# A change to a kernel

A Trainium2 kernel in Tile for eight cores. Each change is traced through the code before it is run; then its result is given, and at the end why.

## The reference

~~~python
import jax, jax.numpy as jnp
from jax import lax
import numpy as np
D_MODEL = 1024
BATCH = 1
SEQ = 2048
DEPTH = 1
HEAD_DIM = 64
N_HEADS = D_MODEL // HEAD_DIM
N_HEADS_A = N_HEADS // 2
N_KV_A = N_HEADS_A // 4
N_HEADS_B = N_HEADS - N_HEADS_A
N_KV_B = N_HEADS_B // 4
D_FF = 4 * D_MODEL
GRID_W = 64
BLOCK = 128
WINDOW = 128
N_BUCKETS = 32
MAX_DISTANCE = 128
ROPE_THETA = 10000.0
EPS = 1e-6
NEG_INF = -1e30
IN_WIDTHS = (N_HEADS_A * HEAD_DIM, N_KV_A * HEAD_DIM, N_KV_A * HEAD_DIM,
             N_HEADS_B * HEAD_DIM, N_KV_B * HEAD_DIM, N_KV_B * HEAD_DIM)
IN_TOTAL = sum(IN_WIDTHS)
kernel_name = "hybrid_axial_global_window_sink_encoder"
def rmsnorm(x, g):
    xf = x.astype(jnp.float32)
    y = xf * lax.rsqrt(jnp.mean(xf * xf, axis=-1, keepdims=True) + EPS)
    return (y * g.astype(jnp.float32)).astype(x.dtype)
def _rope_half(x, ang):
    cos = jnp.cos(ang).astype(x.dtype)
    sin = jnp.sin(ang).astype(x.dtype)
    x1, x2 = jnp.split(x, 2, axis=-1)
    return jnp.concatenate([x1 * cos - x2 * sin, x2 * cos + x1 * sin], axis=-1)
def axial_rope(x, row, col):
    half = HEAD_DIM // 2
    nf = half // 2
    freqs = ROPE_THETA ** (-jnp.arange(nf, dtype=jnp.float32) / nf)
    ang_r = row.astype(jnp.float32)[:, None] * freqs[None, :]
    ang_c = col.astype(jnp.float32)[:, None] * freqs[None, :]
    return jnp.concatenate([_rope_half(x[..., :half], ang_r),
                            _rope_half(x[..., half:], ang_c)], axis=-1)
def t5_bucket(rel):
    nb = N_BUCKETS // 2
    ret = (rel > 0).astype(jnp.int32) * nb
    n = jnp.abs(rel)
    max_exact = nb // 2
    nf = jnp.maximum(n, 1).astype(jnp.float32)
    large = max_exact + (jnp.log(nf / max_exact) / np.float32(np.log(MAX_DISTANCE / max_exact))
                         * (nb - max_exact)).astype(jnp.int32)
    large = jnp.minimum(large, nb - 1)
    return ret + jnp.where(n < max_exact, n, large)
def global_axial_gqa(q, k, v, gq, gk):
    bsz, s_len = q.shape[0], q.shape[1]
    rows = s_len // GRID_W
    row = jnp.repeat(jnp.arange(rows, dtype=jnp.int32), GRID_W)
    col = jnp.tile(jnp.arange(GRID_W, dtype=jnp.int32), rows)
    q = rmsnorm(q, gq).transpose(0, 2, 1, 3)
    k = rmsnorm(k, gk).transpose(0, 2, 1, 3)
    v = v.transpose(0, 2, 1, 3)
    q = axial_rope(q, row, col)
    k = axial_rope(k, row, col)
    grp = N_HEADS_A // N_KV_A
    nblk = s_len // BLOCK
    qb = jnp.moveaxis(q.reshape(bsz, N_KV_A, grp, nblk, BLOCK, HEAD_DIM), 3, 0)
    scale = HEAD_DIM ** -0.5
    def one_block(qblk):
        s = jnp.einsum('bkgqd,bksd->bkgqs', qblk, k).astype(jnp.float32) * scale
        p = jax.nn.softmax(s, axis=-1).astype(v.dtype)
        return jnp.einsum('bkgqs,bksd->bkgqd', p, v)
    o = lax.map(one_block, qb)
    return o.transpose(1, 0, 4, 2, 3, 5).reshape(bsz, s_len, N_HEADS_A * HEAD_DIM)
def window_sink_gqa(q, k, v, sink, rel_table):
    bsz, s_len = q.shape[0], q.shape[1]
    grp = N_HEADS_B // N_KV_B
    nblk = s_len // BLOCK
    span = 3 * BLOCK
    qb = jnp.moveaxis(q.transpose(0, 2, 1, 3).reshape(bsz, N_KV_B, grp, nblk, BLOCK, HEAD_DIM), 3, 0)
    pad = ((0, 0), (0, 0), (BLOCK, BLOCK), (0, 0))
    kp = jnp.pad(k.transpose(0, 2, 1, 3), pad)
    vp = jnp.pad(v.transpose(0, 2, 1, 3), pad)
    a = jnp.arange(BLOCK, dtype=jnp.int32)
    c = jnp.arange(span, dtype=jnp.int32)
    rel = c[None, :] - BLOCK - a[:, None]
    band = jnp.abs(rel) <= WINDOW
    bias = rel_table[t5_bucket(rel)]
    bias = bias.transpose(2, 0, 1).reshape(N_KV_B, grp, BLOCK, span).astype(jnp.float32)
    sink_l = sink.reshape(N_KV_B, grp, 1).astype(jnp.float32)
    scale = HEAD_DIM ** -0.5
    def one_block(args):
        qblk, n = args
        start = n * BLOCK
        kblk = lax.dynamic_slice_in_dim(kp, start, span, axis=2)
        vblk = lax.dynamic_slice_in_dim(vp, start, span, axis=2)
        kpos = start - BLOCK + c
        valid = band & ((kpos >= 0) & (kpos < s_len))[None, :]
        s = jnp.einsum('bkgqd,bksd->bkgqs', qblk, kblk).astype(jnp.float32) * scale + bias
        s = jnp.where(valid, s, NEG_INF)
        m = jnp.maximum(jnp.max(s, axis=-1), sink_l)
        p = jnp.exp(s - m[..., None])
        denom = jnp.sum(p, axis=-1) + jnp.exp(sink_l - m)
        w = (p / denom[..., None]).astype(vblk.dtype)
        return jnp.einsum('bkgqs,bksd->bkgqd', w, vblk)
    o = lax.map(one_block, (qb, jnp.arange(nblk, dtype=jnp.int32)))
    return o.transpose(1, 0, 4, 2, 3, 5).reshape(bsz, s_len, N_HEADS_B * HEAD_DIM)
def setup_float32(seed: int = 0) -> dict:
    key = jax.random.key(0)
    ks = jax.random.split(key, 16)
    f32 = jnp.float32
    def gain(k, shape):
        return 1.0 + 0.02 * jax.random.normal(k, shape, f32)
    return {
        "x": jax.random.normal(ks[0], (BATCH, SEQ, D_MODEL), f32),
        "w_in": jax.random.normal(ks[1], (DEPTH, D_MODEL, IN_TOTAL), f32) * D_MODEL ** -0.5,
        "w_o": jax.random.normal(ks[2], (DEPTH, D_MODEL, D_MODEL), f32) * D_MODEL ** -0.5,
        "g_pre_mix": gain(ks[3], (DEPTH, D_MODEL)),
        "g_post_mix": gain(ks[4], (DEPTH, D_MODEL)),
        "q_norm_a": gain(ks[5], (DEPTH, HEAD_DIM)),
        "k_norm_a": gain(ks[6], (DEPTH, HEAD_DIM)),
        "sink_b": 0.5 * jax.random.normal(ks[7], (DEPTH, N_HEADS_B), f32),
        "rel_bias": 0.5 * jax.random.normal(ks[8], (N_BUCKETS, N_HEADS_B), f32),
        "g_pre_ffn": gain(ks[9], (DEPTH, D_MODEL)),
        "w_ffn_up": jax.random.normal(ks[10], (DEPTH, D_MODEL, D_FF), f32) * D_MODEL ** -0.5,
        "w_ffn_down": jax.random.normal(ks[11], (DEPTH, D_FF, D_MODEL), f32) * D_FF ** -0.5,
        "g_post_ffn": gain(ks[12], (DEPTH, D_MODEL)),
    }
def reference_float32(x, w_in, w_o, g_pre_mix, g_post_mix, q_norm_a, k_norm_a, sink_b, rel_bias,
              g_pre_ffn, w_ffn_up, w_ffn_down, g_post_ffn):
    bsz, s_len, _ = x.shape
    split_idx = [int(i) for i in np.cumsum(IN_WIDTHS)[:-1]]
    for l in range(DEPTH):
        h = rmsnorm(x, g_pre_mix[l])
        proj = h @ w_in[l]
        qa, ka, va, qb, kb, vb = jnp.split(proj, split_idx, axis=-1)
        qa = qa.reshape(bsz, s_len, N_HEADS_A, HEAD_DIM)
        ka = ka.reshape(bsz, s_len, N_KV_A, HEAD_DIM)
        va = va.reshape(bsz, s_len, N_KV_A, HEAD_DIM)
        qb = qb.reshape(bsz, s_len, N_HEADS_B, HEAD_DIM)
        kb = kb.reshape(bsz, s_len, N_KV_B, HEAD_DIM)
        vb = vb.reshape(bsz, s_len, N_KV_B, HEAD_DIM)
        out_a = global_axial_gqa(qa, ka, va, q_norm_a[l], k_norm_a[l])
        out_b = window_sink_gqa(qb, kb, vb, sink_b[l], rel_bias)
        mix = jnp.concatenate([out_a, out_b], axis=-1) @ w_o[l]
        x = x + rmsnorm(mix, g_post_mix[l])
        h = rmsnorm(x, g_pre_ffn[l])
        u = jax.nn.relu(h @ w_ffn_up[l])
        f = (u * u) @ w_ffn_down[l]
        x = x + rmsnorm(f, g_post_ffn[l])
    return x
_drawn_inputs = setup_float32
def setup_float32(seed=0):
    import zlib
    import numpy as np
    out = dict(_drawn_inputs(seed))
    spreads = {}
    factors = {'g_post_mix': 10.369,
     'q_norm_a': 8.0,
     'k_norm_a': 8.0,
     'sink_b': 64.0,
     'g_pre_ffn': 37.899,
     'g_post_ffn': 59.894}
    for name, (base, spread) in spreads.items():
        noise = np.random.default_rng([zlib.crc32(name.encode()), seed]).standard_normal(out[name].shape)
        drawn = base * np.exp(spread * noise) if base else spread * noise
        out[name] = __import__('jax').numpy.asarray(drawn.astype(out[name].dtype))
    for name, factor in factors.items():
        out[name] = (out[name] * factor).astype(out[name].dtype)
    return out
def setup_inputs():
    return {k: jnp.asarray(v).astype(jnp.bfloat16) for k, v in setup_float32(0).items()}
def reference(**inputs):
    out = reference_float32(**{k: v.astype(jnp.float32) for k, v in inputs.items()})
    return jax.tree.map(lambda v: v.astype(jnp.bfloat16), out)
~~~

## The kernel

This version passes the check below.

~~~python
import numpy as np
import ml_dtypes
import concourse.bass as bass
import concourse.tile as tile
from concourse import mybir
from concourse.libnrt import PhysicalAddress
from concourse.replica_groups import get_dma_mask_from_physical, logical_to_physical_core_id
F32 = mybir.dt.float32
BF = mybir.dt.bfloat16
FH = mybir.dt.float16
AF = mybir.ActivationFunctionType
OP = mybir.AluOpType
AX = mybir.AxisListType
GROUPS = [list(range(8))]
EPS = 1e-6
NEG = -1e30
KSC = 256.0
TWO_KSC = float(np.array([KSC, KSC], np.float16).view(np.float32)[0])
WD_FREE = 2
def input_shard_spec():
    return {"x": (None, ("core_a", "core_b", "hbm"), None)}
def _rope_tables():
    freqs = 10000.0 ** (-np.arange(16, dtype=np.float64) / 16)
    s = np.arange(2048)
    ar = (s // 64)[:, None] * freqs[None, :]
    ac = (s % 64)[:, None] * freqs[None, :]
    c = np.concatenate([np.cos(ar), np.cos(ar), np.cos(ac), np.cos(ac)], 1)
    sn = np.concatenate([-np.sin(ar), np.sin(ar), -np.sin(ac), np.sin(ac)], 1)
    return np.stack([c, sn], 1).astype(np.float32)
def _bucket_onehot():
    e = np.zeros((33, 512), np.float32)
    i = np.arange(512)
    rel = i - 255
    n = np.abs(rel)
    nf = np.maximum(n, 1).astype(np.float32)
    large = 8 + (np.log(nf / np.float32(8)) / np.float32(np.log(16.0)) * 8).astype(np.int32)
    large = np.minimum(large, 15)
    b = (rel > 0) * 16 + np.where(n < 8, n, large)
    inb = n <= 128
    e[b[inb], i[inb]] = 1.0
    e[32, ~inb] = NEG
    return np.ascontiguousarray(e[:, ::-1]).astype(ml_dtypes.bfloat16)
def _edge_masks():
    m = np.zeros((8, 128, 2), np.float32)
    m[0, :, 0] = NEG
    m[7, :, 1] = NEG
    return m
KB = 1024
def kernel(tc, ins, outs):
    nc = tc.nc
    V, A, G, T, SY = nc.vector, nc.scalar, nc.gpsimd, nc.tensor, nc.sync
    out = outs[0]
    rope_d = nc.inline_tensor(_rope_tables(), name="rope_tab")
    oneh_d = nc.inline_tensor(_bucket_onehot(), name="bucket_oh")
    edge_d = nc.inline_tensor(_edge_masks(), name="edge_mask")
    vt_d = nc.dram_tensor("vt_scratch", [8, 512], BF)
    pid = nc.gpsimd.partition_id()
    with tc.sbuf_pool(name="pers", bufs=1) as pp, \
            tc.psum_pool(name="ps_s", bufs=1) as pss, \
            tc.psum_pool(name="ps_t", bufs=3) as pst, \
            tc.psum_pool(name="ps_v", bufs=1) as psv, \
            tc.sbuf_pool(name="work", bufs=2) as wk, \
            tc.sbuf_pool(name="map", bufs=1) as xp:
        cursor = [0]
        def xt(shape, dt, name, bufs=1, at=None):
            size = int(np.prod(shape[1:])) * (4 if dt == F32 else 2)
            size = (size + 31) // 32 * 32
            if at is None:
                at = cursor[0]
                cursor[0] += size * bufs
            return xp.tile(shape, dt, name=name, offset=at, bufs=bufs)
        turn = [0]
        def stile(slot=None):
            if slot is None:
                slot = turn[0]
                turn[0] = 1 - slot
            return pss.tile([128, 2, 512], F32, name=f"s{slot}", tag=f"s{slot}")
        def ttile(shape, dt=F32, name="t"):
            return pst.tile(shape, dt, name=name, tag="st")
        A.preload_act_table_set("natural_log_exp_and_others")
        x = pp.tile([128, 2, 1024], BF, name="x")
        idh = pp.tile([128, 128], FH, name="idh")
        idb = pp.tile([128, 128], BF, name="idb")
        flip = pp.tile([128, 128], BF, name="flip")
        idm = pp.tile([128, 128], BF, name="idm")
        gpm = pp.tile([128, 1024], BF, name="gpm")
        gff = pp.tile([128, 1024], BF, name="gff")
        gpf = pp.tile([128, 1024], BF, name="gpf")
        snk = pp.tile([128, 8], BF, name="snk")
        snkp = pp.tile([128, 4, 2], F32, name="snkp")
        nsnkp = pp.tile([128, 4, 2], F32, name="nsnkp")
        two = pp.tile([128, 1], F32, name="two")
        eps = pp.tile([128, 1], F32, name="eps")
        x1 = [pp.tile([128, 1024], F32, name=f"x1_{t}") for t in range(2)]
        u2 = [pp.tile([128, 32, 128], BF, name=f"u2_{t}") for t in range(2)]
        h2T = [pp.tile([128, 8, 128], BF, name=f"h2T_{t}") for t in range(2)]
        evA = xt([128, 8, 772], FH, "evA")
        QA0 = [xt([128, 4, 128], FH, f"QA0_{t}") for t in range(2)]
        QA1 = [xt([128, 4, 128], FH, f"QA1_{t}") for t in range(2)]
        Qb = [xt([128, 4, 128], BF, f"Qb_{t}") for t in range(2)]
        Mx = [xt([128, 4, 128], BF, f"Mx_{t}") for t in range(2)]
        stgB = xt([128, 2, 2, 128], BF, "stgB")
        hal = [xt([128, 2, 128], BF, f"hal{i}") for i in range(2)]
        BT = xt([128, 8, 5, 128], BF, "BT")
        att = [xt([128, 1024], BF, f"att_{t}") for t in range(2)]
        wo = xt([128, 8, 1024], BF, "wo")
        pbase = cursor[0]
        cursor[0] += 5 * KB + 3 * KB + 3 * KB
        ATT_END = cursor[0]
        def ptile(name="p"):
            return xp.tile([128, 512], BF, name=name, offset=pbase, bufs=5, tag="p")
        def petile(name="pe"):
            return xp.tile([128, 2, 384], BF, name=name, offset=pbase + 5 * KB, bufs=2, tag="pe")
        def pTtile(name="pT"):
            return xp.tile([128, 2, 3, 128], BF, name=name, offset=pbase + 8 * KB, bufs=2, tag="pT")
        win = xt([128, 8, 1536], BF, "win")
        xT = [xt([128, 8, 128], FH, f"xT{t}") for t in range(2)]
        g8 = xt([8, 128], BF, "g8")
        g8T = xt([128, 8], F32, "g8T")
        dg = [xt([128, 128], FH, f"dg{t}") for t in range(2)]
        stgV = xt([128, 260], FH, "stgV")
        stgK = xt([128, 256], FH, "stgK")
        rope = xt([128, 2, 2, 64], F32, "rope")
        gq = xt([128, 64], BF, "gq")
        gk = xt([128, 64], BF, "gk")
        gqs = xt([128, 64], BF, "gqs")
        gks = xt([128, 64], BF, "gks")
        edge = xt([128, 2], F32, "edge")
        oneh = xt([33, 512], BF, "oneh")
        taug = xt([33, 8], BF, "taug")
        taup = xt([33, 8], BF, "taup")
        vts = xt([8, 512], BF, "vts")
        warm = xt([128, 512], BF, "warm")
        junk = xt([128, 2, 1024], BF, "junk")
        CQ = xt([128, 2, 64], F32, "CQ")
        SQ = xt([128, 2, 8, 64], F32, "SQ")
        CK = xt([128, 2, 64], F32, "CK")
        SK = xt([128, 2, 2, 64], F32, "SK")
        kr = xt([128, 2, 128], FH, "kr")
        kvb = xt([128, 2, 256], BF, "kvb")
        qbr = xt([128, 2, 4, 2, 64], BF, "qbr")
        qr = xt([128, 2, 4, 2, 64], FH, "qr")
        q1 = xt([128, 512], F32, "q1")
        sqf = xt([128, 2, 512], F32, "sqf")
        raf = xt([128, 2, 512], F32, "raf")
        rbf = xt([128, 2, 512], F32, "rbf")
        sqk = xt([128, 2, 128], F32, "sqk")
        rak = xt([128, 2, 128], F32, "rak")
        rbk = xt([128, 2, 128], F32, "rbk")
        ss = xt([128, 2], F32, "ss")
        rx = xt([128, 2], F32, "rx")
        EARLY_END = cursor[0]
        EN = mybir.EngineType
        order = tc.manual_schedule(engines={EN.PE, EN.Pool, EN.DVE, EN.Activation, EN.SP})
        order.__enter__()
        xin = ins["x"][0].rearrange("(t p) d -> p t d", p=128)
        wv = ins["w_in"][0].rearrange("(k p) f -> p k f", p=128)
        SY.dma_start(out=x[:, 0, :], in_=xin[:, 0, :])
        SY.dma_start(out=g8[:], in_=ins["g_pre_mix"][0].rearrange("(k p) -> k p", p=128))
        SY.dma_start(out=x[:, 1, :], in_=xin[:, 1, :])
        SY.dma_start(out=taug[0:32, :], in_=ins["rel_bias"][:, :])
        SY.dma_start(out=oneh[:], in_=oneh_d[:, :])
        for k in (0, 4):
            SY.dma_start(out=win[:, k:k + 4, 0:256], in_=wv[:, k:k + 4, 512:768])
        SY.dma_start(out=gk[:], in_=ins["k_norm_a"][0].partition_broadcast(128))
        SY.dma_start(out=gq[:], in_=ins["q_norm_a"][0].partition_broadcast(128))
        SY.dma_start(out=win[:, :, 512:1024], in_=wv[:, :, 0:512])
        SY.dma_start(out=win[:, :, 256:512], in_=wv[:, :, 1280:1536])
        def make_ident(dst, base, step, fill=1.0):
            G.memset(dst[:], 0.0)
            G.affine_select(out=dst[:], in_=dst[:], compare_op=OP.not_equal, fill=fill,
                            base=base, pattern=[[step, 128]], channel_multiplier=1)
        make_ident(idh, 0, -1)
        make_ident(idb, 0, -1)
        V.memset(warm[:], 0.0)
        V.memset(eps[:], EPS)
        V.memset(taug[32:33, :], 1.0)
        V.memset(two[:].bitcast(FH), KSC)
        A.copy(evA[64:128, :, 0:256].bitcast(F32), two[64:128].unsqueeze(2).to_broadcast([64, 8, 128]))
        V.memset(evA[0:64, :, 256:512].bitcast(F32), TWO_KSC)
        V.memset(stgV[:].bitcast(BF), 1.0)
        G.dma_start(out=rope[:], in_=rope_d[bass.ds(pid * 256, 256), :, :].rearrange("(t p) a d -> p t a d", p=128))
        G.dma_start(out=edge[:], in_=edge_d[bass.ds(pid, 1), :, :].rearrange("o p a -> (o p) a"))
        G.dma_start(out=snk[:], in_=ins["sink_b"][0].partition_broadcast(128))
        make_ident(flip, -127, 1)
        def clear(t):
            G.memset(QA0[t][64:128], 0.0)
            G.memset(QA1[t][0:64], 0.0)
            G.memset(Mx[t][:], 0.0)
        def warm_up(n):
            wps = ttile([128, 512], name="wps")
            for i in range(n):
                T.matmul(wps[:], lhsT=warm[:, 0:128], rhs=warm[:], start=True, stop=True)
        def rstd(dst, ssq, n):
            A.activation(dst, ssq, AF.Ln, bias=eps[:], scale=1.0 / n)
            A.activation(dst, dst, AF.Exp, scale=-0.5)
        exch = tc.collective(replica_groups=GROUPS, shared_outs=[hal[0][:], hal[1][:], evA[:]], sems=3)
        cc = exch.__enter__()
        G.tensor_copy(taup[:].rearrange("k (g s) -> k g s", s=2), taug[:].rearrange("k (s g) -> k g s", s=2))
        warm_up(8)
        A.activation(junk[:, 0], x[:, 0, :], AF.Square, accum_out=ss[:, 0:1])
        V.scalar_tensor_tensor(out=junk[:, 1], in0=x[:, 1, :], scalar=1.0, in1=x[:, 1, :], op0=OP.mult, op1=OP.mult,
                               accum_out=ss[:, 1:2])
        pg = ttile([128, 8], BF, name="pg")
        T.transpose(pg[:], g8[:], idb[0:8, 0:8])
        warm_up(3)
        for t in range(2):
            rstd(rx[:, t:t + 1], ss[:, t:t + 1], 1024)
            V.tensor_scalar(dg[t][:], idh[:], rx[:, t:t + 1], None, OP.mult)
        V.tensor_copy(g8T[:], pg[:])
        def bias_rows():
            pvt = ttile([8, 512])
            T.matmul(pvt[:], lhsT=taup[:], rhs=oneh[:], start=True, stop=True)
            A.copy(vts[:], pvt[:])
            SY.dma_start(out=vt_d[:, :], in_=vts[:])
            SY.dma_start(out=win[:, 0:4, 1024:1536], in_=wv[:, 0:4, 768:1280])
        def load_bias(E, h):
            return (E.dma_start(out=BT[:, h:h + 4, 1:3, :],
                                in_=bass.AP(vt_d, h * 512 + 1, [[1, 128], [512, 4], [1, 256]])),
                    E.dma_start(out=BT[:, h:h + 4, 4, :],
                                in_=bass.AP(vt_d, h * 512 + 257, [[1, 128], [512, 4], [1, 128]])))
        for t in range(2):
            for hf in range(2):
                pt = ttile([128, 4, 128])
                for k in range(4):
                    kk = hf * 4 + k
                    T.matmul(pt[:, k, :], lhsT=x[:, t, kk * 128:(kk + 1) * 128], rhs=dg[t][:], start=True, stop=True)
                V.tensor_tensor(xT[t][:, hf * 4:hf * 4 + 4, :], pt[:],
                                g8T[:, hf * 4:hf * 4 + 4].unsqueeze(2).to_broadcast([128, 4, 128]), OP.mult)
            if t == 0:
                bias_rows()
        def proj(ps, c0, w):
            for t, k in [(t, k) for t in range(2) for k in range(8)]:
                T.matmul(ps[:, t, 0:w], lhsT=xT[t][:, k, :], rhs=win[:, k, c0:c0 + w], start=k == 0, stop=k == 7)
        def proj1(ps, t, c0, ks):
            for k in ks:
                T.matmul(ps, lhsT=xT[t][:, k, :], rhs=win[:, k, c0:c0 + 512], start=k == 0, stop=k == 7)
        def swap_g(dst, g):
            for b in range(2):
                G.tensor_copy(dst[:].rearrange("p (a b c) -> p a b c", b=2, c=16)[:, :, b, :],
                              g[:].rearrange("p (a b c) -> p a b c", b=2, c=16)[:, :, 1 - b, :])
        swap_g(gks, gk)
        G.tensor_tensor(CK[:], rope[:, :, 0, :], gk[:].unsqueeze(1).to_broadcast([128, 2, 64]), OP.mult)
        for h in range(2):
            G.tensor_tensor(SK[:, :, h, :], rope[:, :, 1, :], gks[:].unsqueeze(1).to_broadcast([128, 2, 64]), OP.mult)
        swap_g(gqs, gq)
        G.tensor_scalar_mul(gq[:], gq[:], 0.125)
        G.tensor_scalar_mul(gqs[:], gqs[:], 0.125)
        G.tensor_tensor(CQ[:], rope[:, :, 0, :], gq[:].unsqueeze(1).to_broadcast([128, 2, 64]), OP.mult)
        def sin_q(t):
            G.tensor_tensor(SQ[:, t], rope[:, t, 1, :].unsqueeze(1).to_broadcast([128, 8, 64]),
                            gqs[:].unsqueeze(1).to_broadcast([128, 8, 64]), OP.mult)
        sin_q(0)
        pka = ttile([128, 2, 128])
        proj(pka, 0, 128)
        A.activation(sqk[:], pka[:], AF.Square)
        warm_up(2)
        psq0 = psv.tile([128, 512], F32, name="psq0", tag="pv")
        proj1(psq0[:], 0, 512, range(8))
        ms = wk.tile([128, 4], F32, name="msk")
        V.tensor_reduce(ms[:], sqk[:].rearrange("p t (h d) -> p (t h) d", d=64), AX.X, OP.add)
        rsk = wk.tile([128, 4], F32, name="rsk")
        rstd(rsk[:], ms[:], 64)
        V.tensor_tensor(rak[:].rearrange("p t (h d) -> p t h d", d=64), pka[:].rearrange("p t (h d) -> p t h d", d=64),
                        CK[:].unsqueeze(2).to_broadcast([128, 2, 2, 64]), OP.mult)
        for b in range(2):
            V.tensor_tensor(rbk[:].rearrange("p t (g b c) -> p t g b c", b=2, c=16)[:, :, :, b, :],
                            pka[:].rearrange("p t (g b c) -> p t g b c", b=2, c=16)[:, :, :, 1 - b, :],
                            SK[:].rearrange("p t h (a b c) -> p t (h a) b c", b=2, c=16)[:, :, :, b, :], OP.mult)
        V.tensor_tensor(rak[:], rak[:], rbk[:], OP.add)
        V.tensor_tensor(kr[:].rearrange("p t (h d) -> p (t h) d", d=64), rak[:].rearrange("p t (h d) -> p (t h) d", d=64),
                        rsk[:].unsqueeze(2).to_broadcast([128, 4, 64]), OP.mult)
        pk = ttile([128, 2, 128], FH)
        for t in range(2):
            T.transpose(pk[:, t, :], kr[:, t, :], idh[:])
        staged = A.copy(stgK[:], pk[:].rearrange("p t c -> p (t c)"))
        A.activation(sqf[:, 0], psq0[:], AF.Square)
        iA = 0
        for s in range(2):
            lo = s * 64
            iA += cc.remote_dma_broadcast_einops(evA[lo:lo + 64, :, s * 256:(s + 1) * 256], stgK[lo:lo + 64],
                                                 remote_sem=cc.sems[1], repeat="R p f -> S p R f")
        def after(inst, dep):
            tc.add_manual_dep(inst.ins, dep.ins.name,
                              mybir.DependencyInfo(mybir.DependencyClass.Sync, mybir.DependencyReason.DATA),
                              reason="bulk load behind the gather")
        after(SY.dma_start(out=win[:, 4:8, 1024:1536], in_=wv[:, 4:8, 768:1280]), staged)
        load_bias(SY, 0)
        ps = stile()
        proj(ps, 128, 384)
        def left_edge(h):
            V.tensor_scalar(BT[:, h:h + 4, 3, :], BT[:, h:h + 4, 4, :], edge[:, 0:1], None, OP.add)
        ms = [wk.tile([128, 8], F32, name="ms") for t in range(2)]
        rs = [wk.tile([128, 8], F32, name="rs") for t in range(2)]
        def rope_q(E, t, q, between=None):
            E.tensor_tensor(raf[:, t].rearrange("p (h d) -> p h d", d=64), q.rearrange("p (h d) -> p h d", d=64),
                            CQ[:, t].unsqueeze(1).to_broadcast([128, 8, 64]), OP.mult)
            for b in range(2):
                E.tensor_tensor(rbf[:, t].rearrange("p (g b c) -> p g b c", b=2, c=16)[:, :, b, :],
                                q.rearrange("p (g b c) -> p g b c", b=2, c=16)[:, :, 1 - b, :],
                                SQ[:, t].rearrange("p h (a b c) -> p (h a) b c", b=2, c=16)[:, :, b, :], OP.mult)
            if between:
                between()
            E.tensor_tensor(raf[:, t], raf[:, t], rbf[:, t], OP.add)
        def norm_q(E, t):
            E.tensor_tensor(qr[:, t].rearrange("p g s d -> p s g d"),
                            raf[:, t].rearrange("p (s g d) -> p s g d", s=2, d=64),
                            rs[t][:].rearrange("p (s g) -> p s g", s=2).unsqueeze(3).to_broadcast([128, 2, 4, 64]),
                            OP.mult)
        def qa_place(t, gs, copy):
            pq = ttile([128, len(gs), 128], FH)
            for g in gs:
                T.transpose(pq[:, g - gs[0], :], qr[:, t, g].rearrange("p s d -> p (s d)"), idh[:])
            copy(QA0[t][0:64, gs[0]:gs[-1] + 1, :], pq[0:64])
            copy(QA1[t][64:128, gs[0]:gs[-1] + 1, :], pq[64:128])
        def qb_place(t):
            pq = ttile([128, 4, 128], BF)
            for g in range(4):
                T.transpose(pq[:, g, :], qbr[:, t, g].rearrange("p s d -> p (s d)"), idb[:])
            A.copy(Qb[t][:], pq[:])
        def qb_scale(t, ps):
            A.activation(qbr[:, t].rearrange("p g s d -> p s g d"),
                         ps.rearrange("p (s g d) -> p s g d", s=2, d=64), AF.Copy, scale=0.125)
        def mean0():
            V.tensor_reduce(ms[0][:], sqf[:, 0].rearrange("p (h d) -> p h d", d=64), AX.X, OP.add)
            rstd(rs[0][:], ms[0][:], 64)
        rope_q(V, 0, psq0[:], mean0)
        norm_q(V, 0)
        A.copy(kvb[:], ps[:, :, 128:384])
        A.copy(stgV[:].bitcast(BF).rearrange("p (t s d) -> p t s d", s=2, d=65)[:, :, :, 0:64],
               ps[:, :, 0:128].rearrange("p t (s d) -> p t s d", d=64))
        psb0, psq1 = stile()[:, 0, :], stile()[:, 0, :]
        proj1(psb0, 0, 1024, range(4))
        pk = ttile([128, 2, 2, 128])
        for t in range(2):
            T.matmul(pk[:, 1 - t, 0, :], lhsT=kvb[:, t, 0:128], rhs=flip[:], start=True, stop=True)
        for t in range(2):
            T.matmul(pk[:, 1 - t, 1, :], lhsT=flip[:], rhs=kvb[:, t, 128:256], start=True, stop=True)
        edges = A.copy(stgB[:], pk[:])
        for d in load_bias(SY, 4):
            after(d, edges)
        G.tensor_copy(snkp[:], snk[:].rearrange("p (s g) -> p g s", s=2))
        G.tensor_scalar_mul(nsnkp[:], snkp[:], -1.0)
        make_ident(idm, 0, -1, -1.0 / KSC)
        clear(0)
        clear(1)
        for arm in tc.SwitchCoreId([mybir.EngineType.Pool]):
            rank = arm.logical % 8
            phys = [logical_to_physical_core_id(arm.logical - rank + r, arm.node_id_4) for r in range(8)]
            for side, peer in ((0, (rank + 1) % 8), (1, (rank + 7) % 8)):
                pa = PhysicalAddress.from_phys(phys[peer])
                cc.remote_dma(hal[side][:], stgB[:, side], remote_sem=cc.sems[0], pid=pa.pnc, routing_id=pa.rid,
                              dma_engine_mask=get_dma_mask_from_physical(phys[rank], phys[peer]))
        for arm in tc.SwitchCoreId([mybir.EngineType.Pool]):
            rank = arm.logical % 8
            phys = [logical_to_physical_core_id(arm.logical - rank + r, arm.node_id_4) for r in range(8)]
            total = sum(bin(get_dma_mask_from_physical(phys[p], phys[rank])).count("1")
                        for p in ((rank + 1) % 8, (rank + 7) % 8))
            cc.wait_inc(cc.sems[0], total, acquire=[hal[0][:], hal[1][:]], expected_ns=3000)
        iV = cc.remote_dma_broadcast_einops(evA[:, :, 512:772], stgV[:], remote_sem=cc.sems[2], repeat="R p f -> S p R f")
        cc.wait_inc(cc.sems[1], iA, acquire=[evA[:, :, 0:512]])
        arrived = cc.wait_inc(cc.sems[2], iV, acquire=[evA[:, :, 512:772]])
        exch.__exit__(None, None, None)
        sin_q(1)
        qa_place(0, (0, 1), V.tensor_copy)
        qa_place(0, (2, 3), A.copy)
        proj1(psq1, 1, 512, range(4))
        sq8 = sqf[:, 1].rearrange("p (h d) -> p h d", d=64)
        def second_q():
            A.copy(q1[:], psq1)
            rope_q(G, 1, q1[:])
            G.tensor_tensor(sqf[:, 1], q1[:], q1[:], OP.mult)
            w = 32
            while w:
                G.tensor_tensor(sq8[:, :, 0:w], sq8[:, :, 0:w], sq8[:, :, w:2 * w], OP.add)
                w //= 2
        def norm1():
            rstd(rs[1][:], sq8[:, :, 0], 64)
            norm_q(G, 1)
        late = []
        def late_qb(n):
            if not late:
                late.append(psv.tile([128, 512], F32, name="psb1", tag="pv"))
            for k in range(len(late) - 1, len(late) - 1 + n):
                proj1(late[0][:], 1, 1024, (k,))
                late.append(k)
            if len(late) == 9:
                qb_scale(1, late[0][:])
        def kv_b(blk):
            return hal[0] if blk == 0 else hal[1] if blk == 3 else stgB[:, 2 - blk]
        after(SY.dma_start(out=wo[:], in_=ins["w_o"][0].rearrange("(k p) f -> p k f", p=128)), arrived)
        after(SY.dma_start(out=gpm[:], in_=ins["g_post_mix"][0].partition_broadcast(128)), arrived)
        after(SY.dma_start(out=gff[:], in_=ins["g_pre_ffn"][0].partition_broadcast(128)), arrived)
        evA_bf = evA[:].bitcast(BF)
        def v_of(kt, s):
            c = 512 + (kt % 2) * 130 + s * 65
            return evA_bf[:, kt // 2, c:c + 65]
        bst = {}
        def b_front(t, g, slot=None):
            if g == 0:
                bst[t] = (wk.tile([128, 8, 64], F32, name="bo", bufs=1),
                          wk.tile([128, 4, 2], F32, name="nmb"), wk.tile([128, 4, 2], F32, name="dnb"))
            pv, nm, dn = bst[t]
            sb = stile(slot)
            own, far = (slice(0, 256), slice(256, 384)) if t == 0 else (slice(128, 384), slice(0, 128))
            if t == 0:
                for s in range(2):
                    T.matmul(sb[:, s, 0:384], lhsT=idb[:], rhs=BT[:, g * 2 + s, 1:4, :],
                             start=True, stop=False, skip_group_check=True)
            for s in range(2):
                lo = s * 64
                T.matmul(sb[:, s, own], lhsT=Qb[t][lo:lo + 64, g, :], rhs=stgB[lo:lo + 64, :, 0, :],
                         start=t == 1, stop=t == 1, skip_group_check=True)
            for s in range(2):
                lo = s * 64
                T.matmul(sb[:, s, far], lhsT=Qb[t][lo:lo + 64, g, :], rhs=hal[t][lo:lo + 64, 0, :],
                         start=t == 1, stop=True, skip_group_check=True)
            mx = wk.tile([128, 2], F32, name="mxb")
            if t == 0:
                V.tensor_reduce(mx[:], sb[:, :, 0:384], AX.X, OP.max)
                V.scalar_tensor_tensor(out=nm[:, g, :], in0=mx[:], scalar=-1.0, in1=nsnkp[:, g, :],
                                       op0=OP.mult, op1=OP.min)
            else:
                sf = [sb[:, s, 0:384].rearrange("p (b c) -> p b c", b=3) for s in range(2)]
                for s in range(2):
                    V.tensor_tensor_reduce(out=sf[s], in0=sf[s], in1=BT[:, g * 2 + s, 0:5:2, :], scale=1.0,
                                           scalar=snkp[:, g, s:s + 1], op0=OP.add, op1=OP.max,
                                           accum_out=mx[:, s:s + 1])
                V.tensor_scalar(nm[:, g, :], mx[:], -1.0, None, OP.mult)
            pe = petile()
            for s in range(2):
                A.activation(pe[:, s, :], sb[:, s, 0:384], AF.Exp, bias=nm[:, g, s:s + 1],
                             accum_out=dn[:, g, s:s + 1])
            bst[t, g] = pe
            if g == 3:
                es = wk.tile([128, 4, 2], F32, name="esb")
                G.tensor_tensor(es[:], snkp[:], nm[:], OP.add)
                A.activation(es[:], es[:], AF.Exp)
                G.tensor_tensor(dn[:], dn[:], es[:], OP.add)
        def b_turn(t, g):
            pe = bst[t, g]
            pt = ttile([128, 2, 3, 128], BF)
            for s in range(2):
                for b in range(3):
                    T.transpose(pt[:, s, b, :], pe[:, s, b * 128:(b + 1) * 128], idb[:])
            pT = pTtile()
            (V.tensor_copy if t else A.copy)(pT[:], pt[:])
            bst[t, g] = pT
        def b_pv(t, g):
            bo, nm, dn = bst[t]
            pT = bst[t, g]
            pv = ttile([128, 2, 64])
            for s in range(2):
                for b in range(3):
                    T.matmul(pv[:, s, :], lhsT=pT[:, s, b, :], rhs=kv_b(t + 2 - b)[:, 1, s * 64:(s + 1) * 64],
                             start=(s == 0 and b == 0), stop=(s == 1 and b == 2), skip_group_check=True)
            (V.tensor_copy if t else A.copy)(bo[:, g * 2:g * 2 + 2, :], pv[:])
            if g < 3:
                return
            rec = wk.tile([128, 8], F32, name="recb")
            V.reciprocal(rec[:], dn[:].rearrange("p g s -> p (g s)"))
            for s in range(2):
                G.tensor_tensor(att[t][:, 512 + s * 256:768 + s * 256].rearrange("p (g d) -> p g d", d=64),
                                bo[:].rearrange("p (g s) d -> p g s d", s=2)[:, :, s, :],
                                rec[:].rearrange("p (g s) -> p g s", s=2)[:, :, s].unsqueeze(2).to_broadcast([128, 4, 64]),
                                OP.mult)
        mxs = {}
        def s_chunk(t, u, i, single=False, slot=None):
            if i == 0:
                mxs[t, u] = wk.tile([128, 2, 2, 4], F32, name="mxc")
            mxc = mxs[t, u]
            gi, c = divmod(i, 4)
            g = u * 2 + gi
            if single:
                sp = [psv.tile([128, 512], F32, name="sv", tag="pv")[:], ttile([128, 512])[:]]
            else:
                both = stile(slot)
                sp = [both[:, 1 - s, :] for s in range(2)]
            T.matmul(sp[0], lhsT=QA0[t][0:64, g, :], rhs=evA[0:64, 2 * c:2 * c + 2, 0:256],
                     start=True, stop=True)
            T.matmul(sp[1], lhsT=QA1[t][64:128, g, :], rhs=evA[64:128, 2 * c:2 * c + 2, 256:512],
                     start=True, stop=True)
            if single:
                for s in range(2):
                    V.tensor_reduce(mxc[:, gi, 1 - s, c:c + 1], sp[s], AX.X, OP.max)
            else:
                V.tensor_reduce(mxc[:, gi, :, c:c + 1], both[:], AX.X, OP.max)
            if i < 7:
                return
            gs = slice(u * 2, u * 2 + 2)
            V.tensor_reduce(Mx[t][:, gs, 0:65:64], mxc[:], AX.X, OP.max)
        def s_place(t, u):
            gs = slice(u * 2, u * 2 + 2)
            pr = ttile([128, 2, 128])
            for gi in range(2):
                T.matmul(pr[:, gi, :], lhsT=Mx[t][:, u * 2 + gi, :], rhs=idm[:], start=True, stop=True)
            A.copy(QA0[t][64:65, gs, :], pr[64:65])
            A.copy(QA1[t][0:1, gs, :], pr[0:1])
        ps_ = {}
        def st_step(t, u, kt):
            gs = slice(u * 2, u * 2 + 2)
            st = ttile([128, 512])
            r, b = kt // 2, (kt % 2) * 128
            T.matmul(st[:, 0:256], lhsT=evA[:, r, b:b + 128], rhs=QA0[t][:, gs, :],
                     start=True, stop=True)
            T.matmul(st[:, 256:512], lhsT=evA[:, r, 256 + b:384 + b], rhs=QA1[t][:, gs, :],
                     start=True, stop=True)
            p = ptile()
            A.activation(p[:], st[:], AF.Exp)
            ps_[t, u, kt] = p
        def pv_step(t, u, kt):
            if kt == 0:
                ps_[t, u] = psv.tile([128, 4, 65], F32, name="pva", tag="pv")
            pv, p = ps_[t, u], ps_[t, u, kt]
            for j in range(4):
                T.matmul(pv[:, j, :], lhsT=p[:, j * 128:(j + 1) * 128], rhs=v_of(kt, j // 2),
                         start=(kt == 0 and j == 0), stop=(kt == 15 and j == 3), skip_group_check=True)
            if kt < 15:
                return
            gs = slice(u * 2, u * 2 + 2)
            rec = wk.tile([128, 2, 2], F32, name="reca")
            V.reciprocal(rec[:], pv[:].rearrange("p (s g) d -> p s g d", s=2)[:, :, :, 64])
            V.tensor_tensor(att[t][:, 0:512].rearrange("p (s g d) -> p s g d", s=2, d=64)[:, :, gs, :],
                            pv[:].rearrange("p (s g) d -> p s g d", s=2)[:, :, :, 0:64],
                            rec[:].unsqueeze(3).to_broadcast([128, 2, 2, 64]), OP.mult)
        LAG = 3
        def soft(unit, extra):
            for kt in range(16 + LAG):
                if kt < 16:
                    st_step(*unit, kt)
                for e in extra.get(kt, ()):
                    e()
                if kt >= LAG:
                    pv_step(*unit, kt - LAG)
        def plan(*parts):
            d = {}
            for kt, fn, *args in parts:
                d.setdefault(kt, []).append(lambda fn=fn, args=args: fn(*args))
            return d
        mixs = {}
        def mix_turn(t, half):
            if t not in mixs:
                mixs[t] = wk.tile([128, 8, 128], BF, name="aT", bufs=1)
            aT = mixs[t]
            pt = ttile([128, 4, 128], BF)
            for k in range(4):
                T.transpose(pt[:, k, :], att[t][:, (half * 4 + k) * 128:(half * 4 + k + 1) * 128], idb[:])
            V.tensor_copy(aT[:, half * 4:half * 4 + 4, :], pt[:])
        def mix_mm(t, ks):
            if ks[0] == 4:
                mixs[t, 0] = stile(0 if t == 0 else 1)
            aT, ps = mixs[t], mixs[t, 0]
            for k in ks:
                for n in range(2):
                    T.matmul(ps[:, n, :], lhsT=aT[:, k, :], rhs=wo[:, k, n * 512:(n + 1) * 512],
                             start=k == 4, stop=k == 3)
        def mix_norm(t):
            psf_ = mixs[t, 0][:].rearrange("p n c -> p (n c)")
            jk = wk.tile([128, 1024], BF, name="jk", bufs=1)
            s2 = wk.tile([128, 1], F32, name="s2")
            A.activation(jk[:], psf_, AF.Square, accum_out=s2[:])
            rs = wk.tile([128, 1], F32, name="rs1")
            rstd(rs[:], s2[:], 1024)
            tmp = wk.tile([128, 1024], F32, name="tmp", bufs=1)
            V.scalar_tensor_tensor(out=tmp[:], in0=psf_, scalar=rs[:], in1=gpm[:], op0=OP.mult, op1=OP.mult)
            V.tensor_tensor(x1[t][:], tmp[:], x[:, t, :], OP.add)
        def mix_norm2(t):
            jk2 = wk.tile([128, 1024], BF, name="jk", bufs=1)
            s3 = wk.tile([128, 1], F32, name="s3")
            if t == 0:
                V.scalar_tensor_tensor(out=jk2[:], in0=x1[t][:], scalar=1.0, in1=x1[t][:], op0=OP.mult, op1=OP.mult,
                                       accum_out=s3[:])
            else:
                A.activation(jk2[:], x1[t][:], AF.Square, accum_out=s3[:])
            rs2 = wk.tile([128, 1], F32, name="rs2")
            rstd(rs2[:], s3[:], 1024)
            mixs[t, 1] = h2 = wk.tile([128, 1024], BF, name="h2", bufs=1)
            V.scalar_tensor_tensor(out=h2[:], in0=x1[t][:], scalar=rs2[:], in1=gff[:], op0=OP.mult, op1=OP.mult)
        def mix_h2T(t):
            h2 = mixs[t, 1]
            pt = ttile([128, 8, 128], BF)
            for k in range(8):
                T.transpose(pt[:, k, :], h2[:, k * 128:(k + 1) * 128], idb[:])
            V.tensor_copy(h2T[t][:], pt[:])
        ups = {}
        def up_piece(t, q, f, slot=None):
            if f == 0:
                ups[t, q] = stile(slot)
            ps = ups[t, q]
            ff = q * 8 + f
            for k in range(8):
                T.matmul(ps[:, f // 4, (f % 4) * 128:(f % 4 + 1) * 128],
                         lhsT=wup[ff // 4][:, k, (f % 4) * 128:(f % 4 + 1) * 128], rhs=h2T[t][:, k, :],
                         start=k == 0, stop=k == 7)
            if f == 7:
                r = wk.tile([128, 8, 128], BF, name="r")
                A.activation(r[:], ps[:].rearrange("p a (f c) -> p (a f) c", f=4), AF.Relu)
                V.tensor_tensor(u2[t][:, q * 8:(q + 1) * 8, :], r[:], r[:], OP.mult)
        def up_block(t, q, slot=None):
            for f in range(8):
                up_piece(t, q, f, slot)
        def ffn_down(t, between=None):
            if t == 0:
                ps = stile()
                parts = [(0, ps[:, 0, :]), (512, ps[:, 1, :])]
                order = [(n, ff) for ff in range(32) for n in range(2)]
            else:
                last = psv.tile([128, 512], F32, name="last", tag="pv")
                parts = [(0, stile()[:, 0, :]), (512, stile()[:, 0, 0:256]), (768, last[:, 0:256])]
                order = [(n, ff) for n in range(3) for ff in range(32)]
            for i, (n, ff) in enumerate(order):
                if i == 48 and between:
                    between()
                c, ps = parts[n]
                T.matmul(ps, lhsT=u2[t][:, ff, :], rhs=wdn[ff // 4][:, ff % 4, c:c + ps.shape[-1]],
                         start=ff == 0, stop=ff == 31)
            return parts
        def tail(t, parts):
            fg = [wk.tile([128, 512], F32, name=f"fg{n}", bufs=1) for n in range(2)]
            jk = wk.tile([128, 1024], BF, name="jk", bufs=1)
            s2 = [wk.tile([128, 1], F32, name=f"s2t{n}") for n in range(len(parts))]
            for n, (c, ps) in enumerate(parts):
                w = ps.shape[-1]
                A.activation(jk[:, c:c + w], ps, AF.Square, accum_out=s2[n][:])
                V.tensor_tensor(fg[c // 512][:, c % 512:c % 512 + w], ps, gpf[:, c:c + w], OP.mult)
            sm = s2[0]
            for n in range(1, len(parts)):
                nxt = wk.tile([128, 1], F32, name=f"sm{n}")
                G.tensor_tensor(nxt[:], sm[:], s2[n][:], OP.add)
                sm = nxt
            rs = wk.tile([128, 1], F32, name="rs1")
            rstd(rs[:], sm[:], 1024)
            o = [wk.tile([128, 512], BF, name=f"o{n}") for n in range(2)]
            for n in range(2):
                V.scalar_tensor_tensor(out=o[n][:], in0=fg[n][:], scalar=rs[:],
                                       in1=x1[t][:, n * 512:(n + 1) * 512], op0=OP.mult, op1=OP.add)
            return o
        wdv = ins["w_ffn_down"][0].rearrange("(f p) d -> p f d", p=128)
        s_chunk(0, 0, 0, True)
        proj1(psb0, 0, 1024, range(4, 8))
        qb_scale(0, psb0)
        left_edge(0)
        s_chunk(0, 0, 1, True)
        qb_place(0)
        s_chunk(0, 0, 2, True)
        proj1(psq1, 1, 512, range(4, 8))
        second_q()
        b_front(0, 0)
        b_front(0, 1)
        left_edge(4)
        s_chunk(0, 0, 3, True)
        b_turn(0, 0)
        b_front(0, 2)
        b_turn(0, 1)
        b_pv(0, 0)
        s_chunk(0, 0, 4, True)
        b_front(0, 3)
        s_chunk(0, 0, 5, False, 1)
        b_turn(0, 2)
        b_pv(0, 1)
        late_qb(3)
        s_chunk(0, 0, 6, False, 1)
        s_chunk(0, 0, 7, False, 0)
        late_qb(2)
        b_turn(0, 3)
        norm1()
        late_qb(3)
        turn[0] = 1
        s_chunk(0, 1, 0)
        s_place(0, 0)
        b_pv(0, 2)
        s_chunk(0, 1, 1)
        b_pv(0, 3)
        G.tensor_scalar(BT[:, :, 0, :], BT[:, :, 1, :], edge[:, 1:2], None, OP.add)
        order.__exit__(None, None, None)
        order = tc.manual_schedule(engines={EN.PE, EN.Pool})
        order.__enter__()
        soft((0, 0), plan((2, qa_place, 1, (0, 1, 2, 3), A.copy), (9, qb_place, 1), *[(2 * j - 3, s_chunk, 0, 1, j) for j in range(2, 8)],
                          (13, s_chunk, 1, 0, 0), (15, s_chunk, 1, 0, 1), (17, s_place, 0, 1)))
        wuv = ins["w_ffn_up"][0].rearrange("(k p) f -> p k f", p=128)
        wup = []
        for q in range(8):
            w = xt([128, 8, 512], BF, f"wup{q}", at=ATT_END + q * 8 * KB)
            after(SY.dma_start(out=w[:], in_=wuv[:, :, q * 512:(q + 1) * 512]), arrived)
            wup.append(w)
        after(SY.dma_start(out=gpf[:], in_=ins["g_post_ffn"][0].partition_broadcast(128)), arrived)
        soft((0, 1), plan(*[(2 * j - 3, s_chunk, 1, 0, j) for j in range(2, 8)], (12, mix_turn, 0, 1),
                          (13, s_chunk, 1, 1, 0), (15, s_chunk, 1, 1, 1), (17, s_place, 1, 0)))
        soft((1, 0), plan((0, s_chunk, 1, 1, 2, False, 0), (1, mix_turn, 0, 0),
                          *[(2 * j - 5, s_chunk, 1, 1, j, False, 1) for j in range(3, 8)],
                          (2, mix_mm, 0, (4, 5)), (4, mix_mm, 0, (6, 7)), (6, mix_mm, 0, (0, 1)),
                          (8, mix_mm, 0, (2, 3)), (9, mix_norm, 0), (13, s_place, 1, 1), (14, mix_norm2, 0)))
        soft((1, 1), plan((5, mix_h2T, 0),
                          *[(k, b_front, 1, g, 1) for g, k in enumerate((2, 6, 9, 12))],
                          *[(k, b_turn, 1, g) for g, k in enumerate((6, 9, 12, 15))],
                          *[(k, b_pv, 1, g) for g, k in enumerate((8, 11, 14, 17))],
                          *[(f + 6, up_piece, 0, 0, f, 0) for f in range(8)],
                          *[(f + 14, up_piece, 0, 1, f, 0) for f in range(5)]))
        up_piece(0, 1, 5)
        up_piece(0, 1, 6)
        mix_turn(1, 1)
        mix_turn(1, 0)
        up_piece(0, 1, 7)
        mix_mm(1, (4, 5, 6, 7, 0, 1, 2, 3))
        mix_norm(1)
        mix_norm2(1)
        turn[0] = 0
        wdn = []
        for c in range(8):
            at = ATT_END + 64 * KB + c * 8 * KB if c < WD_FREE else (c - WD_FREE) * 8 * KB
            w = xt([128, 4, 1024], BF, f"wdn{c}", at=at)
            after(SY.dma_start(out=w[:], in_=wdv[:, c * 4:(c + 1) * 4, :]), arrived)
            wdn.append(w)
        for q in (2, 3):
            up_block(0, q)
        o0 = tail(0, ffn_down(0, lambda: mix_h2T(1)))
        for q in range(4):
            up_block(1, q)
        o1 = tail(1, ffn_down(1))
        order.__exit__(None, None, None)
        SIDES = (range(1, 4), range(4, 8))
        recv = [[[xt([128, len(rs_), 512], BF, f"recv{t}{n}{i}", at=ATT_END + t * 16 * KB + n * 8 * KB + i * 3 * KB)
                  for i, rs_ in enumerate(SIDES)] for n in range(2)] for t in range(2)]
        ov = out[0].rearrange("(r t p) (n c) -> t n p r c", t=2, p=128, n=2)
        bufs = [b[:] for rt in recv for rn in rt for b in rn]
        with tc.collective(replica_groups=GROUPS, shared_outs=bufs, sems=8) as cc:
            for t, o in enumerate((o0, o1)):
                for arm in tc.SwitchCoreId([EN.Pool]):
                    rank = arm.logical % 8
                    phys = [logical_to_physical_core_id(arm.logical - rank + r, arm.node_id_4) for r in range(8)]
                    masks = [get_dma_mask_from_physical(p, phys[0]) for p in phys]
                    if rank:
                        pa = PhysicalAddress.from_phys(phys[0])
                        i = int(rank >= 4)
                        for n in range(2):
                            cc.remote_dma(recv[t][n][i][:, rank - SIDES[i][0], :], o[n][:],
                                          remote_sem=cc.sems[4 * t + 2 * n + i],
                                          pid=pa.pnc, routing_id=pa.rid, dma_engine_mask=masks[rank])
                    else:
                        if t == 0:
                            cc.wait_entry_barrier(synchronizes=bufs)
                        for n in range(2):
                            for i, rs_ in enumerate(SIDES):
                                cc.wait_inc(cc.sems[4 * t + 2 * n + i], sum(bin(masks[r]).count("1") for r in rs_),
                                            acquire=[recv[t][n][i][:]])
                for arm in tc.SwitchCoreId([EN.SP]):
                    if arm.logical % 8 == 0:
                        for n in range(2):
                            SY.dma_start(out=ov[t, n][:, 0, :], in_=o[n][:])
                        for n in range(2):
                            SY.dma_start(out=ov[t, n][:, 1:4], in_=recv[t][n][0][:])
                            SY.dma_start(out=ov[t, n][:, 4:8], in_=recv[t][n][1][:])
~~~

## The check

Each version is built for the chip and then run in the instruction-level simulator with its race detector on. The run must end, and the outputs must be finite and agree with the reference within bounds. A version can fail by a data race, a semaphore race, a deadlock, NaN or inf, wrong values, a read of memory that it has not written, or a refusal by the build. The simulator fills memory that was never written with NaN and refuses most reads of bytes that still belong to an earlier tile. Tile gives a tile its slot at its first write; tiles of one tag take their slots in the order in which the code first writes them, while other ready work may be reordered; a deadlock over slots is found when the kernel is built.

## Change 1, to the kernel above

~~~diff
--- before.py
+++ after.py
@@ -149,6 +149,8 @@
         rbk = xt([128, 2, 128], F32, "rbk")
         ss = xt([128, 2], F32, "ss")
         rx = xt([128, 2], F32, "rx")
+        QN = xt([128, 2, 128], FH, "QN")
+        half = [xt([128, 512], F32, f"half{i}") for i in range(2)]
         EARLY_END = cursor[0]
         EN = mybir.EngineType
         order = tc.manual_schedule(engines={EN.PE, EN.Pool, EN.DVE, EN.Activation, EN.SP})
@@ -273,8 +275,8 @@
         pk = ttile([128, 2, 128], FH)
         for t in range(2):
             T.transpose(pk[:, t, :], kr[:, t, :], idh[:])
+        A.activation(sqf[:, 0], psq0[:], AF.Square)
         staged = A.copy(stgK[:], pk[:].rearrange("p t c -> p (t c)"))
-        A.activation(sqf[:, 0], psq0[:], AF.Square)
         iA = 0
         for s in range(2):
             lo = s * 64
@@ -313,6 +315,7 @@
                 T.transpose(pq[:, g - gs[0], :], qr[:, t, g].rearrange("p s d -> p (s d)"), idh[:])
             copy(QA0[t][0:64, gs[0]:gs[-1] + 1, :], pq[0:64])
             copy(QA1[t][64:128, gs[0]:gs[-1] + 1, :], pq[64:128])
+            return pq
         def qb_place(t):
             pq = ttile([128, 4, 128], BF)
             for g in range(4):
@@ -362,7 +365,9 @@
         arrived = cc.wait_inc(cc.sems[2], iV, acquire=[evA[:, :, 512:772]])
         exch.__exit__(None, None, None)
         sin_q(1)
-        qa_place(0, (0, 1), V.tensor_copy)
+        pq = qa_place(0, (0, 1), V.tensor_copy)
+        A.activation(QN[0:64], pq[0:64, 0:2], AF.Copy, scale=-1.0)
+        A.activation(QN[64:128], pq[64:128, 0:2], AF.Copy, scale=-1.0)
         qa_place(0, (2, 3), A.copy)
         proj1(psq1, 1, 512, range(4))
         sq8 = sqf[:, 1].rearrange("p (h d) -> p h d", d=64)
@@ -466,7 +471,7 @@
                                 OP.mult)
         mxs = {}
         def s_chunk(t, u, i, single=False, slot=None):
-            if i == 0:
+            if (t, u) not in mxs:
                 mxs[t, u] = wk.tile([128, 2, 2, 4], F32, name="mxc")
             mxc = mxs[t, u]
             gi, c = divmod(i, 4)
@@ -487,8 +492,29 @@
                 V.tensor_reduce(mxc[:, gi, :, c:c + 1], both[:], AX.X, OP.max)
             if i < 7:
                 return
-            gs = slice(u * 2, u * 2 + 2)
-            V.tensor_reduce(Mx[t][:, gs, 0:65:64], mxc[:], AX.X, OP.max)
+            s_max(t, u)
+        def s_pair(t, u, gi, i):
+            if (t, u) not in mxs:
+                mxs[t, u] = wk.tile([128, 2, 2, 4], F32, name="mxc")
+                G.memset(mxs[t, u][:], -3.0e38)
+            mxc = mxs[t, u]
+            g = u * 2 + gi
+            tiles = []
+            for s, lo, Q in ((0, 0, QA0), (1, 64, QA1)):
+                a, b = ttile([128, 512]), psv.tile([128, 512], F32, name="sv", tag="pv")
+                K = [evA[lo:lo + 64, c * 2:c * 2 + 2, s * 256:(s + 1) * 256] for c in (2 * i, 2 * i + 1)]
+                T.matmul(a[:], lhsT=Q[t][lo:lo + 64, g, :], rhs=K[0], start=True, stop=False)
+                T.matmul(a[:], lhsT=QN[lo:lo + 64, g, :], rhs=K[1], start=False, stop=True)
+                T.matmul(b[:], lhsT=Q[t][lo:lo + 64, g, :], rhs=K[1], start=True, stop=True)
+                A.activation(half[s][:], a[:], AF.Relu)
+                tiles.append(b)
+            for s in range(2):
+                V.tensor_tensor_reduce(out=half[s][:], in0=tiles[s][:], in1=half[s][:], scale=1.0, scalar=-3.0e38,
+                                       op0=OP.add, op1=OP.max, accum_out=mxc[:, gi, 1 - s, i:i + 1])
+            if gi == 1 and i == 1:
+                s_max(t, u)
+        def s_max(t, u):
+            V.tensor_reduce(Mx[t][:, u * 2:u * 2 + 2, 0:65:64], mxs[t, u][:], AX.X, OP.max)
         def s_place(t, u):
             gs = slice(u * 2, u * 2 + 2)
             pr = ttile([128, 2, 128])
@@ -636,31 +662,27 @@
                                        in1=x1[t][:, n * 512:(n + 1) * 512], op0=OP.mult, op1=OP.add)
             return o
         wdv = ins["w_ffn_down"][0].rearrange("(f p) d -> p f d", p=128)
-        s_chunk(0, 0, 0, True)
+        s_pair(0, 0, 0, 0)
         proj1(psb0, 0, 1024, range(4, 8))
         qb_scale(0, psb0)
         left_edge(0)
-        s_chunk(0, 0, 1, True)
+        s_pair(0, 0, 0, 1)
         qb_place(0)
-        s_chunk(0, 0, 2, True)
+        s_pair(0, 0, 1, 0)
         proj1(psq1, 1, 512, range(4, 8))
         second_q()
         b_front(0, 0)
         b_front(0, 1)
         left_edge(4)
-        s_chunk(0, 0, 3, True)
+        s_pair(0, 0, 1, 1)
         b_turn(0, 0)
         b_front(0, 2)
         b_turn(0, 1)
         b_pv(0, 0)
-        s_chunk(0, 0, 4, True)
+        late_qb(3)
         b_front(0, 3)
-        s_chunk(0, 0, 5, False, 1)
         b_turn(0, 2)
         b_pv(0, 1)
-        late_qb(3)
-        s_chunk(0, 0, 6, False, 1)
-        s_chunk(0, 0, 7, False, 0)
         late_qb(2)
         b_turn(0, 3)
         norm1()
~~~

### Trace

1. Hunks in order.
- Two map-pool allocations after `rx`: `QN` [128,2,128] FH and `half0/half1` [128,512] F32.
- The Square of `psq0` moves ahead of `staged` on the scalar queue.
- `qa_place` returns `pq`; its first call gains two ACT reads of `pq` that write `QN`.
- `s_chunk` creates `mxc` when its key is absent, and its last line becomes `s_max`.
- New `s_pair` uses two `st` tiles, two `pv` tiles, `half`, and `mxc` with a Pool memset.
- The driver swaps eight `s_chunk(0,0,*)` calls for four `s_pair` calls and moves `late_qb(3)` before `b_front(0,3)`.

2. Space. Bytes past `ATT_END`:
- `win` 24576, `xT` 4096, `g8` to `dg` 800, `stgV` 544, `stgK` 512, `rope` 1024, the four gain vectors 512, giving 32064.
- `edge` 32, `oneh` 1024, `taug` and `taup` 64, `vts` 1024, `warm` 1024, `junk` 4096, giving 39328.
- `CQ` to `SK` 6144, `kr` 512, `kvb` 1024, `qbr` 2048, `qr` 2048, `q1` 2048, giving 53152.
- `sqf`, `raf`, `rbf` 12288; the three key scratches 3072; `ss` and `rx` 64, giving 68576.
- The change adds 512 + 4096, giving 73184.

`at = ATT_END + 64 * KB + c * 8 * KB` for c = 1 already ends at 81920, so the pool's top does not move. Nothing before `QN` shifts either. The new tiles lie under `wdn0` (65536 to 73728), which already overlapped `sqk` to `rx`; its load gains dependencies on early `half` and `QN` readers only.

3. Moved Square. It needs `psq0`, which `proj1(psq0[:], 0, 512, range(8))` writes on PE before the `pk` transposes that `staged` needs. ACT waits on PE work already issued, and its reader `mean0` comes later. No cycle forms.

4. `QN`. `pq` is [128,2,128] FH with s = 0 in rows 0 to 63 and s = 1 in rows 64 to 127. The lines `A.activation(QN[0:64], pq[0:64, 0:2], AF.Copy, scale=-1.0)` and its twin cover all 128 rows and both g. Negation in FH is exact. Could ACT and DVE collide in `pq`'s bank? The Trainium skill's PSUM page says two engines in one bank and quadrant raise an error, even reading; these are accesses to one tile, which Tile serializes by bank. `s_pair` is called only with t = 0, u = 0, so g = 0, 1, inside `QN`.

5. Arithmetic of `s_pair`. `a` receives Q·K0 with `start=True, stop=False`, then (−Q)·K1 with `start=False`. No matmul lies between them, so the second adds where the first set the bits. `a` = s0 − s1 and `b` = s1. Relu(a) + b equals max(s0, s1). First trip, gi = 0, i = 0: chunks c = 0, 1, ranks 0 to 3. Last, gi = 1, i = 1: c = 2, 3, ranks 4 to 7. Each chunk is two ranks by 256 columns, 512 in all, matching [128,512]. The key slices `s * 256:(s + 1) * 256` on rows `lo:lo + 64` match those of `s_chunk`. Scores are bounded near 8·8·64/8 = 512, far from any fp32 trouble.

6. Maximum columns. `accum_out=mxc[:, gi, 1 - s, i:i + 1]` fills columns 0 and 1; are 2 and 3 ever read unwritten? `s_max` reduces all four. `G.memset(mxs[t, u][:], -3.0e38)` writes the whole tile first, on Pool into SBUF, and the overlap with the accumulator writes is a tracked dependency. With 1 − s, s = 0 goes to Mx column 64 and s = 1 to column 0, which `s_place` copies from `pr[64:65]` into `QA0` and `pr[0:1]` into `QA1`. That agrees.

7. The fused reduce: `in0=tiles[s][:]` is in PSUM and `in1=half[s][:]` in SBUF, so only one tensor input is in PSUM. Out is the same fp32 SBUF address element for element. `scalar=-3.0e38` is the seed of the max, as `snkp` is in `b_front`, and is representable in fp32. Relu of an fp32 PSUM tile on ACT is legal; the ScalarE page lists relu as filler in every set.

8. The single `pv` slot. In one call `b` for s = 1 takes the slot that `b` for s = 0 holds, and that one's last reader, `tensor_tensor_reduce` for s = 0, is written after the s = 1 matmuls. Does this close a cycle? PE order: a0, a0, b0, a1, a1, b1. PE stops at b1 until DVE finishes reduce 0. That reduce needs b0 (done), `half[0]` from Relu 0, and the memset. Relu 0 needs only a0 and, from call two, the previous reduce on `half[0]`. DVE reaches reduce 0 before reduce 1, so it does not sit behind anything needing b1. ACT has Relu 0 then Relu 1; Relu 1 needs a1, issued ahead of b1. Manual order is per engine, so DVE can advance while PE waits. A graph without a cycle remains.

9. Earlier entries on those queues, call by call. Call 1: DVE has `qa_place` copies behind it, and the slot's former owner `psq0` was last read by ACT Square and `rope_q`, both earlier. The Pool memset follows `sin_q(1)`, after the gather waits that `evA` needs anyway. Call 2: `left_edge(0)` precedes on DVE and waits for the `BT` and `edge` loads, which do not depend on b1. Call 4: `left_edge(4)` and the two `b_front` reductions wait on earlier PE work and DMAs; the two `petile` slots hold only pe0 and pe1. No PE instruction behind b1 is needed by anything in front of the reduce.

10. Three `st` slots: a0 and a1 per call, each freed by its Relu. Call 1 follows two `pq` tiles, whose readers are already in DVE and ACT order. Different row tiles (rows 0 and 64) in one bank: a0 and a1 use separate slots, and b0 and b1 share `pv` only across the reduce's release. The PSUM row-tile hazard is therefore closed.

11. `late_qb(3)` earlier. `psb1` takes `pv` after reduce 1 of call 4 and keeps it until `qb_scale(1, ...)`; between lie `b_front`, `b_turn` and `b_pv`, which use `st` or `s0/s1`, and `norm1`, which uses neither. Counts 3 + 2 + 3 still give eight k and length 9. The removed `s_chunk` calls had explicit slots or single mode, so `turn` is unaffected; `b_front` still alternates 1, 0, 1, 0.

12. Later `s_chunk` keys (0,1), (1,0), (1,1) each begin with i = 0, so the new test creates them at the same place. `mxc` has two slots; (1,0) reuses (0,0)'s after `s_max`, which precedes.

13. Weighing. The riskiest new access is b1's write into the one `pv` bank before its predecessor's reader is written; it closes because reduce 0 depends only on b0, Relu 0 and the memset, none behind b1. Arithmetic gives the same stabilising maximum up to rounding, and softmax cancels it. No fault found; the forecast is a pass, with residual doubt about the builder's handling of that slot order.

Verdict before the run: it passes the check (chance of passing: 79 in 100).

### Result

The version passed the check.

## Why change 1 passed

A near version produced NaN or inf:

~~~text
concourse.bass_interp.WorkerFailure: Worker process crashed during simulation: 2 (exit code 1), 3 (exit code 1), 4 (exit code 1), 5 (exit code 1), 6 (exit code 1)
Worker 2 raised bass_rust.NonfiniteError: dt.float32@t_2324_set:[[512, 128], [1, 512]]_acted has 1 nonfinite elements, 0.00152587890625%
(The other workers' errors are in this exception's `raised`, and on stderr.)
~~~

From that version to this one:

~~~diff
--- before.py
+++ after.py
@@ -511,5 +511,5 @@
             for s in range(2):
                 V.tensor_tensor_reduce(out=half[s][:], in0=tiles[s][:], in1=half[s][:], scale=1.0, scalar=-3.0e38,
-                                       op0=OP.add, op1=OP.max, accum_out=mxc[:, gi, s, i:i + 1])
+                                       op0=OP.add, op1=OP.max, accum_out=mxc[:, gi, 1 - s, i:i + 1])
             if gi == 1 and i == 1:
                 s_max(t, u)
~~~

The easiest place to break was the head index of the new maximum. In `s_pair`, head `s` = 0 reads `QA0`; its row maximum must reach row 64 of `QA0`, because `evA[64:128, :, 0:256]` holds the constant `KSC`. The code carries it there: `accum_out=mxc[:, gi, 1 - s, i:i + 1]` puts head 0 in index 1, `Mx[t][:, u * 2:u * 2 + 2, 0:65:64]` sends index 1 to column 64, and `A.copy(QA0[t][64:65, gs, :], pr[64:65])` fetches it. Head 1 goes through index 0 and column 0 to `QA1[t][0:1]`.

The near version's only difference is `s` for `1 - s`, so each head subtracts the other head's maximum. Where a score exceeds that by more than about 88, the fp32 exponential overflows. Its message names a float32 [128, 512] tile `t`, "acted", with 1 nonfinite element of 65536 (0.0015%). That is likely `A.activation(p[:], st[:], AF.Exp)`, since `st` is such a tile. The rule comes from the code's row layout.

The pair trick itself holds: `a` sums s0 − s1, Relu(a) + s1 is the larger, and the -3.0e38 memset fills the two unused columns.

On a chip. No chip run of this version is shown, and a pass in the simulator leaves that open.

The trace in hindsight. The forecast was right. Step 6 decided it: "s = 0 goes to Mx column 64 and s = 1 to column 0" is the mapping that the near version breaks. Steps 5, 8 and 10 close the sum, the single `pv` slot and the row tiles.

False in step 9: "after the gather waits that `evA` needs anyway". Here `cc.wait_inc` on `cc.sems[1]` and on `cc.sems[2]`, without `block_collective=True`, executes nothing on Pool, and the memset does not touch the acquired `evA`, so it does not wait for the gather's arrivals. The closing of the cycle question is unharmed.

The byte sum in step 2 recounts to 73184, under 73728. The doubt in step 13 about the builder's slot order is settled by the pass.

To carry over. When a rewritten reduction feeds a later row-placement, follow each head's index from accumulator through column and row to the constant rows it multiplies; a swapped head subtracts a wrong softmax maximum and can overflow the exponential.
